# A change to a kernel

A Trainium2 kernel in Tile. Each change is traced through the code before it is run; then its result is given, and at the end why.

## The inputs

From the reference program:

~~~python
D_MODEL = 1024
BATCH = 1
SEQ = 1024
DEPTH = 1
CHUNK = 64
BAND_CHUNKS = 9
ATTN_HEADS = 8
HEAD_DIM = 64
ATTN_WIDTH = ATTN_HEADS * HEAD_DIM
POOL_WINDOWS = (2, 4, 8, 16)
POOL_GROUPS = len(POOL_WINDOWS)
POOL_WIDTH = D_MODEL // 2
POOL_GROUP_DIM = POOL_WIDTH // POOL_GROUPS
MAX_REL_DIST = 256
N_REL = 2 * MAX_REL_DIST + 1
D_FF = 2816
CONV_WIDTH = 3
N_BRANCH = 2
IN_WIDTH = 3 * ATTN_WIDTH + POOL_WIDTH + N_BRANCH * D_MODEL
EPS = 1e-6
kernel_name = "hybrid_chunk_attn_pool_sandwich"
_drawn_inputs = setup_inputs
def setup_inputs(seed: int = 0) -> dict:
    key = jax.random.key(seed)
    ks = jax.random.split(key, 20)
    f32 = jnp.float32
    def nrm(k, shape, s):
        return jax.random.normal(k, shape, f32) * s
    return {
        "x": jax.random.normal(ks[0], (BATCH, SEQ, D_MODEL), f32),
        "norm_mix_pre": 1.0 + nrm(ks[1], (DEPTH, D_MODEL), 0.05),
        "w_in": nrm(ks[2], (DEPTH, D_MODEL, IN_WIDTH), D_MODEL ** -0.5),
        "b_gate": nrm(ks[3], (DEPTH, N_BRANCH * D_MODEL), 0.01),
        "rel_bias": nrm(ks[4], (DEPTH, ATTN_HEADS, N_REL), 0.1),
        "w_attn_out": nrm(ks[5], (DEPTH, ATTN_WIDTH, D_MODEL), ATTN_WIDTH ** -0.5),
        "w_pool_group": nrm(ks[6], (DEPTH, POOL_GROUPS, POOL_GROUP_DIM, POOL_GROUP_DIM), POOL_GROUP_DIM ** -0.5),
        "pool_scale": 1.0 + nrm(ks[7], (DEPTH, POOL_WIDTH), 0.1),
        "w_pool_out": nrm(ks[8], (DEPTH, POOL_WIDTH, D_MODEL), POOL_WIDTH ** -0.5),
        "w_o": nrm(ks[9], (DEPTH, D_MODEL, D_MODEL), D_MODEL ** -0.5),
        "norm_mix_post": 1.0 + nrm(ks[10], (DEPTH, D_MODEL), 0.05),
        "norm_ffn_pre": 1.0 + nrm(ks[11], (DEPTH, D_MODEL), 0.05),
        "w_up": nrm(ks[12], (DEPTH, D_MODEL, 2 * D_FF), D_MODEL ** -0.5),
        "conv_w": nrm(ks[13], (DEPTH, CONV_WIDTH, 2 * D_FF), CONV_WIDTH ** -0.5),
        "conv_b": nrm(ks[14], (DEPTH, 2 * D_FF), 0.01),
        "w_down": nrm(ks[15], (DEPTH, D_FF, D_MODEL), D_FF ** -0.5),
        "norm_ffn_post": 1.0 + nrm(ks[16], (DEPTH, D_MODEL), 0.05),
    }
def setup_inputs(seed=0):
    import zlib
    import numpy as np
    out = dict(_drawn_inputs(seed))
    spreads = {}
    factors = {'b_gate': 8.0, 'rel_bias': 6.42, 'conv_b': 7.049}
    for name, (base, spread) in spreads.items():
        noise = np.random.default_rng([zlib.crc32(name.encode()), seed]).standard_normal(out[name].shape)
        drawn = base * np.exp(spread * noise) if base else spread * noise
        out[name] = __import__('jax').numpy.asarray(drawn.astype(out[name].dtype))
    for name, factor in factors.items():
        out[name] = (out[name] * factor).astype(out[name].dtype)
    return out
~~~

## The kernel

This version passes the check below.

~~~python
from contextlib import ExitStack
import numpy as np
import concourse.bass as bass
import concourse.tile as tile
from concourse import mybir
from concourse._compat import with_exitstack
from concourse.masks import make_identity
F32 = mybir.dt.float32
F32R = mybir.dt.float32r
AF = mybir.ActivationFunctionType
ALU = mybir.AluOpType
PSUM = bass.MemoryType.PSUM
DRAM = bass.MemoryType.DRAM
P = 128
S = 1024
D = 1024
H = 8
DH = 64
DFF = 2816
NG = DFF // P
POOL_WINDOWS = (2, 4, 8, 16)
EPS = 1e-6
C_GPRE = 0
C_BGATE = 8
C_PSCALE = 24
C_CB = 28
C_CW = 72
C_INV = 204
NCOL = 220
IN_PAIRS = (
    [(12, 13), (14, 15)]
    + [(0, 4), (1, 5), (2, 6), (3, 7)]
    + [(8, 9), (10, 11)]
    + [(16 + m, 24 + m) for m in range(8)]
)
@with_exitstack
def trunk(ctx, tc, xq, xn, w_in, cols, bias, w_ao, w_pg, w_po, w_o, gpost, w_up, w_dn, out):
    nc = tc.nc
    A, V, G = nc.scalar, nc.vector, nc.gpsimd
    const = ctx.enter_context(tc.tile_pool(name="const", bufs=1))
    rawp = ctx.enter_context(tc.tile_pool(name="rawp", bufs=5))
    wsp = ctx.enter_context(tc.tile_pool(name="wsp", bufs=5))
    dram = ctx.enter_context(tc.tile_pool(name="dram", bufs=1, space=DRAM))
    qk_d = dram.tile([4, 2, P, S], F32, name="qk_d")
    v_d = dram.tile([4, P, S], F32, name="v_d")
    sig_d = dram.tile([16, P, S], F32, name="sig_d")
    mx_d = dram.tile([4, P, S], F32, name="mx_d")
    tb_d = dram.tile([8, P, S], F32, name="tb_d")
    x1_d = dram.tile([8, P, D], F32, name="x1_d")
    g_d = dram.tile([NG, P, S], F32, name="g_d")
    cv = const.tile([P, NCOL], F32, name="cv")
    ident = const.tile([P, P], F32, name="ident")
    def raw_tile(name):
        return rawp.tile([P, 2048], F32, tag="raw", name=name)
    def split(hi, lo, src):
        A.copy(hi, src)
        V.tensor_tensor(lo, src, hi.bitcast(F32), ALU.subtract)
    def mm3(ps, wh, wl, xh, xl, start, stop):
        n = len(wh)
        for i in range(n):
            for p, (a, b) in enumerate(((wh, xh), (wh, xl), (wl, xh))):
                nc.tensor.matmul(
                    ps, a[i], b[i],
                    start=start and i == 0 and p == 0,
                    stop=stop and i == n - 1 and p == 2,
                    skip_group_check=True,
                )
    def split_w(src, name):
        wh = wsp.tile([P, 4, P], F32R, tag="wh", name=f"wh_{name}")
        wl = wsp.tile([P, 4, P], F32R, tag="wl", name=f"wl_{name}")
        split(wh, wl, src)
        return wh, wl
    def build_T(pool, q):
        T = {}
        def sp(name, src):
            hi = pool.tile([P, 4, 512], F32R, tag=f"{name}h", name=f"{name}h")
            lo = pool.tile([P, 4, 512], F32R, tag=f"{name}l", name=f"{name}l")
            for c in range(2):
                split(hi[:, 2 * c:2 * c + 2], lo[:, 2 * c:2 * c + 2], src[:, 2 * c:2 * c + 2])
            T[name] = (hi, lo)
        def sub(o, a, b, eng):
            for c in range(2):
                s = slice(2 * c, 2 * c + 2)
                eng.tensor_tensor(o[:, s], a[:, s], b[:, s], ALU.subtract)
        b11, b12, b21, b22 = q[0, 0], q[0, 1], q[1, 0], q[1, 1]
        sp("B11", b11)
        sub(b11, b12, b11, V)
        sp("T1", b11)
        sub(b12, b22, b12, V)
        sub(b11, b22, b11, V)
        sp("T2", b11)
        sp("B22", b22)
        sp("T3", b12)
        sp("B21", b21)
        sub(b21, b21, b11, V)
        sp("T4", b21)
        return T
    def strassen(raw, T, psp, tmp, name, evict):
        w = raw.rearrange("p (f q k c) -> p f q k c", f=2, q=2, k=4)
        w11, w12, w21, w22 = w[:, 0, 0], w[:, 0, 1], w[:, 1, 0], w[:, 1, 1]
        def st(n):
            return tmp.tile([P, 4, P], F32, tag="S", name=f"{n}_{name}", bufs=6)
        def pt(n):
            return tmp.tile([P, 512], F32, tag="pp", name=f"{n}_{name}", bufs=5)
        s1, s2, s3, s4 = st("s1"), st("s2"), st("s3"), st("s4")
        G.tensor_tensor(s1, w21, w22, ALU.add)
        G.tensor_tensor(s2, s1, w11, ALU.subtract)
        G.tensor_tensor(s4, w12, s2, ALU.subtract)
        G.tensor_tensor(s3, w11, w21, ALU.subtract)
        X = psp.tile([P, 512], F32, tag="X", name=f"X_{name}")
        Y = psp.tile([P, 512], F32, tag="Y", name=f"Y_{name}")
        Z = psp.tile([P, 512], F32, tag="Z", name=f"Z_{name}")
        def prod(ps, wsrc, tn, start, n):
            wh, wl = split_w(wsrc, f"{n}_{name}")
            th, tl = T[tn]
            mm3(ps, [wh[:, i] for i in range(4)], [wl[:, i] for i in range(4)],
                [th[:, i] for i in range(4)], [tl[:, i] for i in range(4)], start, True)
        p1, p5, u2 = pt("p1"), pt("p5"), pt("u2")
        prod(X, w11, "B11", True, "1")
        A.copy(p1, X)
        prod(Y, s1, "T1", True, "5")
        A.copy(p5, Y)
        prod(X, s2, "T2", False, "6")
        A.copy(u2, X)
        prod(Y, s4, "B22", False, "3")
        evict(0, 1, Y, u2)
        prod(X, s3, "T3", False, "7")
        evict(1, 1, X, p5)
        prod(Z, w12, "B21", True, "2")
        evict(0, 0, Z, p1)
        prod(X, w22, "T4", False, "4")
        evict(1, 0, X, None)
    def rstd_of(r, ssq, tmp, n):
        v = tmp.tile([P, n], F32, tag="rs_v", name="rs_v")
        s = tmp.tile([P, n], F32, tag="rs_s", name="rs_s")
        a = tmp.tile([P, n], F32, tag="rs_a", name="rs_a")
        V.tensor_scalar(v, ssq, 1.0 / D, EPS, ALU.mult, ALU.add)
        A.activation(s, v, AF.Sqrt)
        V.reciprocal(r, s)
        V.tensor_tensor(a, r, r, ALU.mult)
        V.tensor_tensor(a, a, v, ALU.mult)
        V.tensor_scalar(a, a, -0.5, 1.5, ALU.mult, ALU.add)
        V.tensor_tensor(r, r, a, ALU.mult)
    with ExitStack() as ph:
        Tp = ph.enter_context(tc.tile_pool(name="Tp1", bufs=1))
        tmp = ph.enter_context(tc.tile_pool(name="tmp1", bufs=2))
        psp = ph.enter_context(tc.tile_pool(name="ps1", bufs=2, space=PSUM))
        q = {}
        for ij in ((0, 0), (0, 1), (1, 1), (1, 0)):
            t = raw_tile("xq")
            q[ij] = t.rearrange("p (k n) -> p k n", k=4)
            nc.sync.dma_start(t, xq[ij[0], ij[1]])
            if ij == (0, 0):
                nc.sync.dma_start(cv, cols)
                w0 = raw_tile("win")
                nc.sync.dma_start(w0, w_in[0])
        make_identity(nc, ident)
        ones = const.tile([P, 1], F32, name="ones")
        G.memset(ones, 1.0)
        acc = [tmp.tile([P, 512], F32, tag="pp", bufs=5, name=f"acc{j}") for j in range(2)]
        for (i, j), t in q.items():
            for k in range(4):
                if (i, j) in ((0, 0), (0, 1)) and k == 0:
                    A.activation(acc[j], t[:, k], AF.Square)
                else:
                    sq = tmp.tile([P, 512], F32, tag="pp", bufs=5, name="sq")
                    A.activation(sq, t[:, k], AF.Square)
                    G.tensor_tensor(acc[j], acc[j], sq, ALU.add)
                c = C_GPRE + 4 * i + k
                V.tensor_scalar(t[:, k], t[:, k], cv[:, c:c + 1], None, ALU.mult)
        T = build_T(Tp, q)
        ssq = psp.tile([P, 512], F32, tag="m", name="ssq")
        for b in range(8):
            nc.tensor.matmul(ssq[:, b:b + 1], acc[b // 4][:, (b % 4) * P:(b % 4 + 1) * P], ones,
                             start=True, stop=True)
        r8 = tmp.tile([P, 8], F32, tag="r8", name="r8")
        rstd_of(r8, ssq[:, 0:8], tmp, 8)
        rstd_b = tmp.tile([P, S], F32, tag="rstd_b", name="rstd_b", bufs=1)
        for j in range(2):
            rb = tmp.tile([P, 4, P], F32, tag="pp", bufs=5, name="rb")
            V.tensor_copy(rb, r8[:, 4 * j:4 * j + 4].unsqueeze(2).to_broadcast([P, 4, P]))
            rps = psp.tile([P, 512], F32, tag="m", name="rps")
            for b in range(4):
                nc.tensor.matmul(rps[:, b * P:(b + 1) * P], rb[:, b], ident, start=True, stop=True)
            A.copy(rstd_b[:, 512 * j:512 * j + 512], rps)
        def pooled_path(u, m):
            w = POOL_WINDOWS[m]
            E = 16 + S
            src = u
            step = 1
            lo = 0
            while step < w:
                dst = tmp.tile([P, E], F32, tag="o", bufs=5, name=f"pl{m}_{step}")
                lo += step
                G.tensor_tensor(dst[:, lo:], src[:, lo:], src[:, lo - step:E - step], ALU.add)
                src = dst
                step *= 2
            pd = tmp.tile([P, S], F32, tag="o", name=f"pd{m}", bufs=5)
            V.scalar_tensor_tensor(pd, src[:, 16:], 1.0 / w, u[:, 16:], ALU.mult, ALU.subtract)
            e = w - 1
            V.tensor_tensor(pd[:, :e], src[:, 16:16 + e], cv[:, C_INV:C_INV + e], ALU.mult)
            V.tensor_tensor(pd[:, :e], pd[:, :e], u[:, 16:16 + e], ALU.subtract)
            wg = tmp.tile([P, P], F32, tag="S", bufs=6, name=f"wg{m}")
            nc.sync.dma_start(wg, w_pg[m])
            wgh = wsp.tile([P, P], F32R, tag="wh", name=f"wgh{m}")
            wgl = wsp.tile([P, P], F32R, tag="wl", name=f"wgl{m}")
            split(wgh, wgl, wg)
            mo = tmp.tile([P, S], F32, tag="o", name=f"mo{m}", bufs=5)
            for j in range(2):
                ph_, pl_ = split_w(pd[:, 512 * j:512 * j + 512].rearrange("p (a b) -> p a b", a=4), "pd")
                ph_, pl_ = ph_.rearrange("p a b -> p (a b)"), pl_.rearrange("p a b -> p (a b)")
                ps = psp.tile([P, 512], F32, tag="m", name=f"mxp{m}")
                mm3(ps, [wgh], [wgl], [ph_], [pl_], True, True)
                A.activation(mo[:, 512 * j:512 * j + 512], ps, AF.Identity,
                             scale=cv[:, C_PSCALE + m:C_PSCALE + m + 1])
            nc.sync.dma_start(mx_d[m], mo)
        for pi, (f0, f1) in enumerate(IN_PAIRS):
            if pi == 0:
                raw = w0
            else:
                raw = raw_tile("win")
                nc.sync.dma_start(raw, w_in[pi])
            isu = f0 in (12, 14)
            if isu:
                ot = []
                for f in range(2):
                    u = tmp.tile([P, 16 + S], F32, tag="o", bufs=5, name=f"u{f0 + f}")
                    G.memset(u[:, :16], 0.0)
                    ot.append(u)
                dst = [u[:, 16:] for u in ot]
            else:
                ot = [tmp.tile([P, S], F32, tag="o", name=f"o{pi}_{f}", bufs=5) for f in range(2)]
                dst = ot
            def evict(f, t, ps, add, dst=dst, fb=(f0, f1)):
                ts_ = slice(512 * t, 512 * t + 512)
                d = dst[f][:, ts_]
                src = ps
                if add is not None:
                    V.tensor_tensor(d, ps, add, ALU.add)
                    src = d
                if fb[f] < 4:
                    V.scalar_tensor_tensor(d, src, DH ** -0.5, rstd_b[:, ts_], ALU.mult, ALU.mult)
                else:
                    V.tensor_tensor(d, src, rstd_b[:, ts_], ALU.mult)
                if fb[f] >= 16:
                    c = C_BGATE + fb[f] - 16
                    A.activation(d, d, AF.Sigmoid, bias=cv[:, c:c + 1])
            strassen(raw, T, psp, tmp, f"i{pi}", evict)
            for f, fb in enumerate((f0, f1)):
                if isu:
                    pooled_path(ot[f], fb - 12)
                elif fb < 8:
                    nc.sync.dma_start(qk_d[fb % 4, fb // 4], ot[f])
                elif fb < 12:
                    nc.sync.dma_start(v_d[fb - 8], ot[f])
                else:
                    nc.sync.dma_start(sig_d[fb - 16], ot[f])
    atp = ExitStack()
    ap_ = atp.enter_context(tc.tile_pool(name="atp", bufs=1, side="right"))
    ath = ap_.tile([P, 4, S], F32R, name="ath")
    atl = ap_.tile([P, 4, S], F32R, name="atl")
    sgp = atp.enter_context(tc.tile_pool(name="sgp", bufs=2, side="right"))
    def out_block(wsrc, m, xh, xl, ps_tile, name, wp):
        wr = wp.tile([P, 4, P], F32, tag="wr", name=f"wr_{name}{m}")
        nc.sync.dma_start(wr, wsrc[m])
        wh, wl = split_w(wr, f"{name}{m}")
        r = []
        for j in range(2):
            ps = ps_tile()
            s = slice(512 * j, 512 * j + 512)
            mm3(ps, [wh[:, i] for i in range(4)], [wl[:, i] for i in range(4)],
                [xh[:, i, s] for i in range(4)], [xl[:, i, s] for i in range(4)], True, True)
            r.append((s, ps))
        return r
    with ExitStack() as ph:
        atn = ph.enter_context(tc.tile_pool(name="attn", bufs=2, side="right"))
        psS = ph.enter_context(tc.tile_pool(name="psS", bufs=2, space=PSUM))
        psT = ph.enter_context(tc.tile_pool(name="psT", bufs=1, space=PSUM))
        psf = ph.enter_context(tc.tile_pool(name="psf", bufs=2, space=PSUM))
        mxh = atn.tile([P, 4, S], F32R, name="mxh", bufs=1)
        mxl = atn.tile([P, 4, S], F32R, name="mxl", bufs=1)
        PT = []
        for i in range(2):
            pth = atn.tile([P, 6, 256], F32R, name=f"pth{i}", bufs=1)
            ptl = atn.tile([P, 6, 256], F32R, name=f"ptl{i}", bufs=1)
            for t in (pth, ptl):
                G.memset(t[:, 0, 128:256].bitcast(F32), 0.0)
                G.memset(t[:, 5, 0:128].bitcast(F32), 0.0)
            PT.append((pth, ptl))
        def f_tile():
            return psf.tile([P, 512], F32, tag="f", name="f")
        def head_pair(m):
            vt = sgp.tile([P, S], F32, tag="sg", name=f"vt{m}")
            nc.sync.dma_start(vt, v_d[m])
            vv = atn.tile([P, 8, 2, 2, DH], F32R, tag="vv", name=f"vv{m}")
            for b in range(2):
                ps = f_tile()
                for i in range(4):
                    k = 4 * b + i
                    nc.tensor.transpose(ps[:, i * P:(i + 1) * P], vt[:, k * P:(k + 1) * P], ident)
                pv = ps.rearrange("p (k h d) -> p k h d", k=4, h=2)
                hi = vv[:, 4 * b:4 * b + 4, :, 0, :]
                A.copy(hi, pv)
                V.tensor_tensor(vv[:, 4 * b:4 * b + 4, :, 1, :], pv, hi.bitcast(F32), ALU.subtract)
            return vv
        def head(h, vv):
            m, e = h // 2, h % 2
            raw = raw_tile(f"qk{h}").rearrange("p (a n) -> p a n", a=2)
            for i in range(2):
                nc.sync.dma_start(raw[64 * i:64 * i + 64],
                                  qk_d[m, :, e * 64:e * 64 + 64, :].rearrange("a p n -> p a n"))
            qs = atn.tile([P, S], F32R, tag="qs", name=f"qs{h}")
            kh = atn.tile([P, S], F32R, tag="kh", name=f"kh{h}")
            kl = atn.tile([P, S], F32R, tag="kl", name=f"kl{h}")
            A.copy(kh, raw[:, 1])
            A.copy(qs, raw[:, 0])
            V.tensor_tensor(kl, raw[:, 1], kh.bitcast(F32), ALU.subtract)
            V.tensor_tensor(qs[64:128], raw[64:128, 0], qs[64:128].bitcast(F32), ALU.subtract)
            bt = atn.tile([P, 640], F32, tag="bt", name=f"bt{h}")
            nc.sync.dma_start(bt, bias[h])
            G.memset(bt[0:64, 576:640], -1e30)
            G.memset(bt[64:128, 0:64], -1e30)
            for J in range(4):
                pth, ptl = PT[J % 2]
                for a in range(2):
                    j = 2 * J + a
                    n = min(P * (j + 1), 640)
                    k0 = max(0, P * j - 512)
                    pst = psS.tile([P, 1024], F32, tag="s", name="pst")
                    if n == 640:
                        for c in range(2):
                            for x, kk in enumerate((kh, kl)):
                                nc.tensor.matmul(
                                    pst[:, 512 * c:512 * c + 320], qs[:, j * P:(j + 1) * P],
                                    kk[:, k0 + 320 * c:k0 + 320 * c + 320],
                                    start=x == 0, stop=x == 1)
                        sv = pst.rearrange("p (c n) -> p c n", c=2)[:, :, :320]
                        bv = bt.rearrange("p (c n) -> p c n", c=2)
                    else:
                        nn = max(n, 256)
                        for x, kk in enumerate((kh, kl)):
                            nc.tensor.matmul(pst[:, :nn], qs[:, j * P:(j + 1) * P], kk[:, :nn],
                                             start=x == 0, stop=x == 1)
                        sv = pst[:, :n]
                        bv = bt[:, 640 - n:]
                    sm = atn.tile([P, 640], F32, tag="sm", name="sm")
                    so = sm.rearrange("p (c n) -> p c n", c=2) if n == 640 else sm[:, :n]
                    st = atn.tile([P, 4], F32, tag="st", name="st", bufs=4)
                    V.tensor_tensor_reduce(so, sv, bv, -1.0, 3e38, ALU.add, ALU.min, st[:, 0:1])
                    pe = atn.tile([P, 640], F32, tag="pe", name="pe", bufs=3)
                    A.activation(pe[:, :n], sm[:, :n], AF.Exp, scale=-1.0, bias=st[:, 0:1],
                                 accum_out=st[:, 1:2])
                    V.reciprocal(st[:, 2:3], st[:, 1:2])
                    V.tensor_scalar(pe[:, :n], pe[:, :n], st[:, 2:3], None, ALU.mult)
                    tp = psT.tile([P, 1024], F32, tag="t", name="tp")
                    nb = n // P
                    for b in range(nb):
                        nc.tensor.transpose(tp[:, b * P:(b + 1) * P], pe[:, b * P:(b + 1) * P], ident)
                    s0 = 4 + a - (nb - 1)
                    tv = tp[:, :n].rearrange("p (b q) -> p b q", b=nb)
                    hi = pth[:, s0:s0 + nb, a * P:(a + 1) * P]
                    A.copy(hi, tv)
                    V.tensor_tensor(ptl[:, s0:s0 + nb, a * P:(a + 1) * P], tv, hi.bitcast(F32),
                                    ALU.subtract)
                slots = [s for s in range(6) if 2 * J - 4 + s >= 0]
                f = f_tile()
                for s in slots:
                    kb = 2 * J - 4 + s
                    for x, t in enumerate((pth, ptl)):
                        nc.tensor.matmul(f[:, :256], vv[:, kb, e].rearrange("p a d -> p (a d)"),
                                         t[:, s], start=s == slots[0] and x == 0,
                                         stop=s == slots[-1] and x == 1)
                r = slice(64 * e, 64 * e + 64)
                o = slice(64 - 64 * e, 128 - 64 * e)
                sm2 = atn.tile([P, 256], F32, tag="sm2", name="sm2")
                A.copy(sm2[r], f[o, :256])
                V.tensor_tensor(sm2[r], f[r, :256], sm2[r], ALU.add)
                qsl = slice(256 * J, 256 * J + 256)
                A.copy(ath[r, m, qsl], sm2[r])
                V.tensor_tensor(atl[r, m, qsl], sm2[r], ath[r, m, qsl].bitcast(F32), ALU.subtract)
        def yb_block(m):
            sg = sgp.tile([P, S], F32, tag="sg", name=f"sgb{m}")
            nc.sync.dma_start(sg, sig_d[8 + m])
            for s, ps in out_block(w_po, m, mxh, mxl, f_tile, "yb", sgp):
                V.tensor_tensor(sg[:, s], ps, sg[:, s], ALU.mult)
            nc.sync.dma_start(tb_d[m], sg)
        for h in range(H):
            if h % 2 == 0:
                vv = head_pair(h // 2)
            head(h, vv)
            if h == 0:
                for m in range(4):
                    mr = sgp.tile([P, S], F32, tag="sg", name=f"mr{m}")
                    nc.sync.dma_start(mr, mx_d[m])
                    split(mxh[:, m], mxl[:, m], mr)
            yb_block(h)
    mixp = ExitStack()
    mp = mixp.enter_context(tc.tile_pool(name="mixp", bufs=1))
    mixh = mp.tile([P, 8, S], F32R, name="mixh")
    mixl = mp.tile([P, 8, S], F32R, name="mixl")
    wopa = mixp.enter_context(tc.tile_pool(name="wopa", bufs=4))
    with ExitStack() as ph:
        psy = ph.enter_context(tc.tile_pool(name="psy", bufs=4, space=PSUM))
        yp = ph.enter_context(tc.tile_pool(name="yp", bufs=2, side="right"))
        for m in range(8):
            sg = yp.tile([P, S], F32, tag="sga", name=f"sga{m}")
            nc.sync.dma_start(sg, sig_d[m])
            tb = yp.tile([P, S], F32, tag="tb", name=f"tb{m}")
            nc.sync.dma_start(tb, tb_d[m])
            for s, ps in out_block(w_ao, m, ath, atl,
                                   lambda: psy.tile([P, 512], F32, tag="y", name="y"), "ya", sgp):
                V.tensor_tensor(sg[:, s], ps, sg[:, s], ALU.mult)
                V.tensor_tensor(tb[:, s], sg[:, s], tb[:, s], ALU.add)
                split(mixh[:, m, s], mixl[:, m, s], tb[:, s])
    atp.close()
    wopb = mixp.enter_context(tc.tile_pool(name="wopb", bufs=4))
    wo = []
    for k2 in range(4):
        raw = raw_tile(f"wo{k2}")
        nc.sync.dma_start(raw.rearrange("p (k n) -> p k n", k=2),
                          w_o[2 * k2:2 * k2 + 2].rearrange("k p n -> p k n"))
        for k in range(2):
            wop = wopa if k2 < 2 else wopb
            hi = wop.tile([P, D], F32R, tag="woh", name=f"woh{2 * k2 + k}")
            lo = wop.tile([P, D], F32R, tag="wol", name=f"wol{2 * k2 + k}")
            split(hi, lo, raw[:, k * D:(k + 1) * D])
            wo.append((hi, lo))
    q = {(i, j): raw_tile(f"h2_{i}{j}").rearrange("p (k n) -> p k n", k=4)
         for i, j in ((0, 0), (1, 0), (0, 1), (1, 1))}
    with ExitStack() as ph:
        tmp = ph.enter_context(tc.tile_pool(name="tmp4", bufs=2, side="right"))
        psw = ph.enter_context(tc.tile_pool(name="psw", bufs=3, space=PSUM))
        pst4 = ph.enter_context(tc.tile_pool(name="pst4", bufs=1, space=PSUM))
        gp = tmp.tile([P, D], F32, name="gp", bufs=1)
        gf = tmp.tile([P, D], F32, name="gf", bufs=1)
        nc.sync.dma_start(gp, gpost[0:1].to_broadcast([P, D]))
        nc.sync.dma_start(gf, gpost[1:2].to_broadcast([P, D]))
        for t in range(8):
            xt = tmp.tile([P, D], F32, tag="xt", name=f"xt{t}")
            nc.sync.dma_start(xt, xn[t])
            ps = psw.tile([P, D], F32, tag="wo", name=f"wops{t}")
            sl = slice(t * P, t * P + P)
            for k in range(8):
                for x, (a, b) in enumerate(((mixh, 0), (mixh, 1), (mixl, 0))):
                    for c in range(2):
                        nc.tensor.matmul(ps[:, 512 * c:512 * c + 512], a[:, k, sl],
                                         wo[k][b][:, 512 * c:512 * c + 512],
                                         start=k == 0 and x == 0, stop=k == 7 and x == 2)
            st = tmp.tile([P, 4], F32, tag="st4", name=f"st{t}")
            x1 = tmp.tile([P, D], F32, tag="x1", name=f"x1_{t}")
            A.activation(x1, ps, AF.Square, accum_out=st[:, 0:1])
            rstd_of(st[:, 1:2], st[:, 0:1], tmp, 1)
            V.scalar_tensor_tensor(x1, ps, st[:, 1:2], gp, ALU.mult, ALU.mult)
            V.tensor_tensor(x1, x1, xt, ALU.add)
            nc.sync.dma_start(x1_d[t], x1)
            A.activation(xt, x1, AF.Square, accum_out=st[:, 2:3])
            rstd_of(st[:, 3:4], st[:, 2:3], tmp, 1)
            V.scalar_tensor_tensor(xt, x1, st[:, 3:4], gf, ALU.mult, ALU.mult)
            tp = pst4.tile([P, D], F32, tag="tp4", name=f"tp{t}")
            for b in range(8):
                nc.tensor.transpose(tp[:, b * P:(b + 1) * P], xt[:, b * P:(b + 1) * P], ident)
            js = slice((t % 4) * P, (t % 4) * P + P)
            for i in range(2):
                A.copy(q[i, t // 4][:, :, js],
                       tp[:, 512 * i:512 * i + 512].rearrange("p (k n) -> p k n", k=4))
    mixp.close()
    with ExitStack() as ph:
        Tp = ph.enter_context(tc.tile_pool(name="Tp5", bufs=1))
        tmp = ph.enter_context(tc.tile_pool(name="tmp5", bufs=2))
        psp = ph.enter_context(tc.tile_pool(name="ps5", bufs=2, space=PSUM))
        T = build_T(Tp, q)
        for g in range(NG):
            raw = raw_tile(f"wup{g}")
            nc.sync.dma_start(raw, w_up[g])
            hu = []
            for f in range(2):
                u = tmp.tile([P, 2 + S], F32, tag="hu", name=f"hu{g}_{f}", bufs=3)
                G.memset(u[:, :2], 0.0)
                hu.append(u)
            def evict(f, t, ps, add, hu=hu):
                d = hu[f][:, 2 + 512 * t:514 + 512 * t]
                if add is None:
                    A.copy(d, ps)
                else:
                    V.tensor_tensor(d, ps, add, ALU.add)
            strassen(raw, T, psp, tmp, f"u{g}", evict)
            hc = []
            for f in range(2):
                b = g + NG * f
                c = tmp.tile([P, S], F32, tag="hc", name=f"hc{g}_{f}", bufs=3)
                A.activation(c, hu[f][:, 2:], AF.Identity, scale=cv[:, C_CW + 88 + b:C_CW + 89 + b],
                             bias=cv[:, C_CB + b:C_CB + b + 1])
                for i in range(2):
                    V.scalar_tensor_tensor(c, hu[f][:, i:i + S], cv[:, C_CW + 44 * i + b:C_CW + 44 * i + b + 1],
                                           c, ALU.mult, ALU.add)
                hc.append(c)
            A.activation(hc[1], hc[1], AF.Gelu_apprx_tanh)
            V.tensor_tensor(hc[0], hc[0], hc[1], ALU.mult)
            nc.sync.dma_start(g_d[g], hc[0])
    with ExitStack() as ph:
        gpl = ph.enter_context(tc.tile_pool(name="gpl", bufs=24))
        wdp = ph.enter_context(tc.tile_pool(name="wdp", bufs=4))
        tmp = ph.enter_context(tc.tile_pool(name="tmp6", bufs=2))
        psd = ph.enter_context(tc.tile_pool(name="psd", bufs=4, space=PSUM))
        gp = tmp.tile([P, D], F32, name="gp6", bufs=1)
        nc.sync.dma_start(gp, gpost[2:3].to_broadcast([P, D]))
        CH = 2
        for hh in range(2):
            pss = [psd.tile([P, D], F32, tag="dn", name=f"dn{hh}_{t}") for t in range(4)]
            for k2 in range(NG // CH):
                raw = raw_tile(f"wd{hh}_{k2}")
                nc.sync.dma_start(raw.rearrange("p (k n) -> p k n", k=2),
                                  w_dn[2 * k2:2 * k2 + 2].rearrange("k p n -> p k n"))
                wd, gg = [], []
                for k in range(2):
                    kt = 2 * k2 + k
                    hi = wdp.tile([P, D], F32R, tag="wdh", name=f"wdh{hh}_{kt}")
                    lo = wdp.tile([P, D], F32R, tag="wdl", name=f"wdl{hh}_{kt}")
                    split(hi, lo, raw[:, k * D:(k + 1) * D])
                    wd.append((hi, lo))
                    gr = tmp.tile([P, 512], F32, tag="gr", name=f"gr{hh}_{kt}", bufs=3)
                    nc.sync.dma_start(gr, g_d[kt][:, 512 * hh:512 * hh + 512])
                    gh = gpl.tile([P, 512], F32R, tag="gh", name=f"gh{hh}_{kt}")
                    gl = gpl.tile([P, 512], F32R, tag="gl", name=f"gl{hh}_{kt}")
                    split(gh, gl, gr)
                    gg.append((gh, gl))
                for t in range(4):
                    sl = slice(t * P, t * P + P)
                    for k in range(2):
                        kt = 2 * k2 + k
                        for x, (a, b) in enumerate(((0, 0), (0, 1), (1, 0))):
                            for c in range(2):
                                nc.tensor.matmul(
                                    pss[t][:, 512 * c:512 * c + 512], gg[k][a][:, sl],
                                    wd[k][b][:, 512 * c:512 * c + 512],
                                    start=kt == 0 and x == 0, stop=kt == NG - 1 and x == 2)
            for t in range(4):
                tt = 4 * hh + t
                ps = pss[t]
                x1 = tmp.tile([P, D], F32, tag="x16", name=f"x16_{tt}")
                nc.sync.dma_start(x1, x1_d[tt])
                st = tmp.tile([P, 4], F32, tag="st6", name=f"st6_{tt}")
                o = tmp.tile([P, D], F32, tag="o6", name=f"o6_{tt}")
                A.activation(o, ps, AF.Square, accum_out=st[:, 0:1])
                rstd_of(st[:, 1:2], st[:, 0:1], tmp, 1)
                V.scalar_tensor_tensor(o, ps, st[:, 1:2], gp, ALU.mult, ALU.mult)
                V.tensor_tensor(o, o, x1, ALU.add)
                nc.sync.dma_start(out[tt], o)
def _layout(inp):
    a = {k: np.asarray(v) for k, v in inp.items()}
    x = a["x"][0]
    r = {}
    r["xq"] = x.T.reshape(2, 4, P, 2, 512).transpose(0, 3, 2, 1, 4).reshape(2, 2, P, 2048)
    r["xn"] = x.reshape(8, P, D)
    def pairs(w, pr):
        nb = w.shape[1] // P
        w = w.reshape(2, 4, P, nb, P)
        w = w[:, :, :, np.array(pr)]
        return w.transpose(3, 2, 4, 0, 1, 5).reshape(len(pr), P, 2048)
    r["w_in"] = pairs(a["w_in"][0], IN_PAIRS)
    inv = np.broadcast_to((1.0 / np.arange(1, 17)).astype(np.float32)[:, None], (16, P))
    cw = a["conv_w"][0].reshape(3 * 44, P)
    r["cols"] = np.concatenate([
        a["norm_mix_pre"][0].reshape(8, P), a["b_gate"][0].reshape(16, P),
        a["pool_scale"][0].reshape(4, P), a["conv_b"][0].reshape(44, P), cw, inv], 0).T
    idx = np.clip(np.arange(P)[:, None] + 512 - np.arange(640)[None, :], -256, 256) + 256
    r["bias"] = a["rel_bias"][0][:, idx]
    def blocks(w):
        return w.reshape(4, P, 8, P).transpose(2, 1, 0, 3)
    r["w_ao"] = blocks(a["w_attn_out"][0])
    r["w_pg"] = a["w_pool_group"][0]
    r["w_po"] = blocks(a["w_pool_out"][0])
    r["w_o"] = a["w_o"][0].reshape(8, P, D)
    r["gpost"] = np.concatenate([a["norm_mix_post"], a["norm_ffn_pre"], a["norm_ffn_post"]], 0)
    r["w_up"] = pairs(a["w_up"][0], [(i, NG + i) for i in range(NG)])
    r["w_dn"] = a["w_down"][0].reshape(NG, P, D)
    return {k: np.ascontiguousarray(v) for k, v in r.items()}
def kernel(**inputs):
    import concourse.bacc as bacc
    from concourse.bass_utils import run_bass_kernel_spmd
    nc = bacc.Bacc("TRN2", target_bir_lowering=False, num_devices=1, dynamic_dma_scratch_size=1024)
    arrays, args = {}, []
    for name, a in _layout(inputs).items():
        arrays[f"in_{name}"] = a
        args.append(nc.dram_tensor(f"in_{name}", a.shape, mybir.dt.from_np(a.dtype),
                                   kind="ExternalInput").ap())
    args.append(nc.dram_tensor("out_0_dram", (8, P, D), F32, kind="ExternalOutput").ap())
    with tile.TileContext(nc) as tc:
        trunk(tc, *args)
    r = run_bass_kernel_spmd(nc, [arrays], core_ids=[0])
    return r.results[0]["out_0_dram"].reshape(1, S, D)
~~~

## The check

Each version is built for the chip and then run in the instruction-level simulator with its race detector on. The run must end, and the outputs must be finite and agree with the reference within bounds. A version can fail by a data race, a semaphore race, a deadlock, NaN or inf, wrong values, a read of memory that it has not written, or a refusal by the build. The simulator fills memory that was never written with NaN and refuses most reads of bytes that still belong to an earlier tile. Tile gives a tile its slot at its first write; tiles of one tag take their slots in the order in which the code first writes them, while other ready work may be reordered; a deadlock over slots is found when the kernel is built.

## Change 1, to the kernel above

~~~diff
--- before.py
+++ after.py
@@ -28,8 +28,8 @@
 C_INV = 204
 NCOL = 220
 IN_PAIRS = (
-    [(12, 13), (14, 15)]
-    + [(0, 4), (1, 5), (2, 6), (3, 7)]
+    [(0, 4), (1, 5), (2, 6), (3, 7)]
+    + [(12, 13), (14, 15)]
     + [(8, 9), (10, 11)]
     + [(16 + m, 24 + m) for m in range(8)]
 )
@@ -38,8 +38,8 @@
     nc = tc.nc
     A, V, G = nc.scalar, nc.vector, nc.gpsimd
     const = ctx.enter_context(tc.tile_pool(name="const", bufs=1))
-    rawp = ctx.enter_context(tc.tile_pool(name="rawp", bufs=5))
-    wsp = ctx.enter_context(tc.tile_pool(name="wsp", bufs=5))
+    rawp = ctx.enter_context(tc.tile_pool(name="rawp", bufs=6))
+    wsp = ctx.enter_context(tc.tile_pool(name="wsp", bufs=4))
     dram = ctx.enter_context(tc.tile_pool(name="dram", bufs=1, space=DRAM))
     qk_d = dram.tile([4, 2, P, S], F32, name="qk_d")
     v_d = dram.tile([4, P, S], F32, name="v_d")
@@ -52,9 +52,9 @@
     ident = const.tile([P, P], F32, name="ident")
     def raw_tile(name):
         return rawp.tile([P, 2048], F32, tag="raw", name=name)
-    def split(hi, lo, src):
+    def split(hi, lo, src, eng=None):
         A.copy(hi, src)
-        V.tensor_tensor(lo, src, hi.bitcast(F32), ALU.subtract)
+        (eng or V).tensor_tensor(lo, src, hi.bitcast(F32), ALU.subtract)
     def mm3(ps, wh, wl, xh, xl, start, stop):
         n = len(wh)
         for i in range(n):
@@ -65,10 +65,10 @@
                     stop=stop and i == n - 1 and p == 2,
                     skip_group_check=True,
                 )
-    def split_w(src, name):
+    def split_w(src, name, eng=None):
         wh = wsp.tile([P, 4, P], F32R, tag="wh", name=f"wh_{name}")
         wl = wsp.tile([P, 4, P], F32R, tag="wl", name=f"wl_{name}")
-        split(wh, wl, src)
+        split(wh, wl, src, eng)
         return wh, wl
     def build_T(pool, q):
         T = {}
@@ -99,7 +99,7 @@
         w = raw.rearrange("p (f q k c) -> p f q k c", f=2, q=2, k=4)
         w11, w12, w21, w22 = w[:, 0, 0], w[:, 0, 1], w[:, 1, 0], w[:, 1, 1]
         def st(n):
-            return tmp.tile([P, 4, P], F32, tag="S", name=f"{n}_{name}", bufs=6)
+            return tmp.tile([P, 4, P], F32, tag="S", name=f"{n}_{name}", bufs=5)
         def pt(n):
             return tmp.tile([P, 512], F32, tag="pp", name=f"{n}_{name}", bufs=5)
         s1, s2, s3, s4 = st("s1"), st("s2"), st("s3"), st("s4")
@@ -192,7 +192,7 @@
             while step < w:
                 dst = tmp.tile([P, E], F32, tag="o", bufs=5, name=f"pl{m}_{step}")
                 lo += step
-                G.tensor_tensor(dst[:, lo:], src[:, lo:], src[:, lo - step:E - step], ALU.add)
+                V.tensor_tensor(dst[:, lo:], src[:, lo:], src[:, lo - step:E - step], ALU.add)
                 src = dst
                 step *= 2
             pd = tmp.tile([P, S], F32, tag="o", name=f"pd{m}", bufs=5)
@@ -200,7 +200,7 @@
             e = w - 1
             V.tensor_tensor(pd[:, :e], src[:, 16:16 + e], cv[:, C_INV:C_INV + e], ALU.mult)
             V.tensor_tensor(pd[:, :e], pd[:, :e], u[:, 16:16 + e], ALU.subtract)
-            wg = tmp.tile([P, P], F32, tag="S", bufs=6, name=f"wg{m}")
+            wg = tmp.tile([P, P], F32, tag="S", bufs=5, name=f"wg{m}")
             nc.sync.dma_start(wg, w_pg[m])
             wgh = wsp.tile([P, P], F32R, tag="wh", name=f"wgh{m}")
             wgl = wsp.tile([P, P], F32R, tag="wl", name=f"wgl{m}")
@@ -214,6 +214,7 @@
                 A.activation(mo[:, 512 * j:512 * j + 512], ps, AF.Identity,
                              scale=cv[:, C_PSCALE + m:C_PSCALE + m + 1])
             nc.sync.dma_start(mx_d[m], mo)
+        later = []
         for pi, (f0, f1) in enumerate(IN_PAIRS):
             if pi == 0:
                 raw = w0
@@ -246,9 +247,12 @@
                     c = C_BGATE + fb[f] - 16
                     A.activation(d, d, AF.Sigmoid, bias=cv[:, c:c + 1])
             strassen(raw, T, psp, tmp, f"i{pi}", evict)
+            for a in later:
+                pooled_path(*a)
+            later = []
             for f, fb in enumerate((f0, f1)):
                 if isu:
-                    pooled_path(ot[f], fb - 12)
+                    later.append((ot[f], fb - 12))
                 elif fb < 8:
                     nc.sync.dma_start(qk_d[fb % 4, fb // 4], ot[f])
                 elif fb < 12:
@@ -260,10 +264,10 @@
     ath = ap_.tile([P, 4, S], F32R, name="ath")
     atl = ap_.tile([P, 4, S], F32R, name="atl")
     sgp = atp.enter_context(tc.tile_pool(name="sgp", bufs=2, side="right"))
-    def out_block(wsrc, m, xh, xl, ps_tile, name, wp):
+    def out_block(wsrc, m, xh, xl, ps_tile, name, wp, eng=None):
         wr = wp.tile([P, 4, P], F32, tag="wr", name=f"wr_{name}{m}")
         nc.sync.dma_start(wr, wsrc[m])
-        wh, wl = split_w(wr, f"{name}{m}")
+        wh, wl = split_w(wr, f"{name}{m}", eng)
         r = []
         for j in range(2):
             ps = ps_tile()
@@ -275,7 +279,7 @@
     with ExitStack() as ph:
         atn = ph.enter_context(tc.tile_pool(name="attn", bufs=2, side="right"))
         psS = ph.enter_context(tc.tile_pool(name="psS", bufs=2, space=PSUM))
-        psT = ph.enter_context(tc.tile_pool(name="psT", bufs=1, space=PSUM))
+        psT = ph.enter_context(tc.tile_pool(name="psT", bufs=2, space=PSUM))
         psf = ph.enter_context(tc.tile_pool(name="psf", bufs=2, space=PSUM))
         mxh = atn.tile([P, 4, S], F32R, name="mxh", bufs=1)
         mxl = atn.tile([P, 4, S], F32R, name="mxl", bufs=1)
@@ -292,7 +296,7 @@
         def head_pair(m):
             vt = sgp.tile([P, S], F32, tag="sg", name=f"vt{m}")
             nc.sync.dma_start(vt, v_d[m])
-            vv = atn.tile([P, 8, 2, 2, DH], F32R, tag="vv", name=f"vv{m}")
+            vv = rawp.tile([P, 8, 2, 2, DH], F32R, tag="raw", name=f"vv{m}")
             for b in range(2):
                 ps = f_tile()
                 for i in range(4):
@@ -315,13 +319,14 @@
             A.copy(kh, raw[:, 1])
             A.copy(qs, raw[:, 0])
             V.tensor_tensor(kl, raw[:, 1], kh.bitcast(F32), ALU.subtract)
-            V.tensor_tensor(qs[64:128], raw[64:128, 0], qs[64:128].bitcast(F32), ALU.subtract)
+            G.tensor_tensor(qs[64:128], raw[64:128, 0], qs[64:128].bitcast(F32), ALU.subtract)
             bt = atn.tile([P, 640], F32, tag="bt", name=f"bt{h}")
             nc.sync.dma_start(bt, bias[h])
             G.memset(bt[0:64, 576:640], -1e30)
             G.memset(bt[64:128, 0:64], -1e30)
             for J in range(4):
                 pth, ptl = PT[J % 2]
+                pes = []
                 for a in range(2):
                     j = 2 * J + a
                     n = min(P * (j + 1), 640)
@@ -343,45 +348,66 @@
                                              start=x == 0, stop=x == 1)
                         sv = pst[:, :n]
                         bv = bt[:, 640 - n:]
-                    sm = atn.tile([P, 640], F32, tag="sm", name="sm")
+                    sm = atn.tile([P, 640], F32, tag="sm", name="sm", bufs=3)
                     so = sm.rearrange("p (c n) -> p c n", c=2) if n == 640 else sm[:, :n]
                     st = atn.tile([P, 4], F32, tag="st", name="st", bufs=4)
                     V.tensor_tensor_reduce(so, sv, bv, -1.0, 3e38, ALU.add, ALU.min, st[:, 0:1])
-                    pe = atn.tile([P, 640], F32, tag="pe", name="pe", bufs=3)
+                    pe = atn.tile([P, 640], F32, tag="pe", name="pe", bufs=4)
                     A.activation(pe[:, :n], sm[:, :n], AF.Exp, scale=-1.0, bias=st[:, 0:1],
                                  accum_out=st[:, 1:2])
                     V.reciprocal(st[:, 2:3], st[:, 1:2])
-                    V.tensor_scalar(pe[:, :n], pe[:, :n], st[:, 2:3], None, ALU.mult)
-                    tp = psT.tile([P, 1024], F32, tag="t", name="tp")
-                    nb = n // P
-                    for b in range(nb):
-                        nc.tensor.transpose(tp[:, b * P:(b + 1) * P], pe[:, b * P:(b + 1) * P], ident)
-                    s0 = 4 + a - (nb - 1)
-                    tv = tp[:, :n].rearrange("p (b q) -> p b q", b=nb)
-                    hi = pth[:, s0:s0 + nb, a * P:(a + 1) * P]
-                    A.copy(hi, tv)
-                    V.tensor_tensor(ptl[:, s0:s0 + nb, a * P:(a + 1) * P], tv, hi.bitcast(F32),
-                                    ALU.subtract)
+                    G.tensor_scalar(pe[:, :n], pe[:, :n], st[:, 2:3], None, ALU.mult)
+                    pes.append((pe, n // P))
+                fl = [t.rearrange("p s q -> p (s q)") for t in (pth, ptl)]
+                (pa, na), (pb, nb) = pes
+                sa, sb = 5 - na, 6 - nb
+                if J == 0:
+                    banks = [[(pa, 0, 1, sa, 0), (pb, 0, 2, sb, 1)]]
+                elif J == 1:
+                    banks = [[(pa, 0, 3, sa, 0)], [(pb, 0, 4, sb, 1)]]
+                else:
+                    banks = [[(pa, 1, 4, 1, 0)], [(pa, 0, 1, 0, 0), (pb, 0, 1, 1, 1)], [(pb, 1, 4, 2, 1)]]
+                for runs in banks:
+                    tp = psT.tile([P, 512], F32, tag="t", name="tp")
+                    c = 0
+                    for pe, b0, n, s0, a in runs:
+                        for b in range(b0, b0 + n):
+                            nc.tensor.transpose(tp[:, c * P:(c + 1) * P], pe[:, b * P:(b + 1) * P], ident)
+                            c += 1
+                    if J >= 2 and len(runs) == 2:
+                        moves = [(0, 2, [t[:, 0:768].rearrange("p (b q) -> p b q", b=2)[:, :, :P] for t in fl])]
+                    else:
+                        moves, c = [], 0
+                        for pe, b0, n, s0, a in runs:
+                            moves.append((c, n, [t[:, s0:s0 + n, a * P:(a + 1) * P] for t in (pth, ptl)]))
+                            c += n
+                    for c, n, (hi, lo) in moves:
+                        tv = tp[:, c * P:(c + n) * P].rearrange("p (b q) -> p b q", b=n)
+                        A.copy(hi, tv)
+                        V.tensor_tensor(lo, tv, hi.bitcast(F32), ALU.subtract)
+                if J % 2 == 0:
+                    f = f_tile()
                 slots = [s for s in range(6) if 2 * J - 4 + s >= 0]
-                f = f_tile()
+                fo = f[:, 256 * (J % 2):256 * (J % 2) + 256]
                 for s in slots:
                     kb = 2 * J - 4 + s
                     for x, t in enumerate((pth, ptl)):
-                        nc.tensor.matmul(f[:, :256], vv[:, kb, e].rearrange("p a d -> p (a d)"),
+                        nc.tensor.matmul(fo, vv[:, kb, e].rearrange("p a d -> p (a d)"),
                                          t[:, s], start=s == slots[0] and x == 0,
                                          stop=s == slots[-1] and x == 1)
+                if J % 2 == 0:
+                    continue
                 r = slice(64 * e, 64 * e + 64)
                 o = slice(64 - 64 * e, 128 - 64 * e)
-                sm2 = atn.tile([P, 256], F32, tag="sm2", name="sm2")
-                A.copy(sm2[r], f[o, :256])
-                V.tensor_tensor(sm2[r], f[r, :256], sm2[r], ALU.add)
-                qsl = slice(256 * J, 256 * J + 256)
-                A.copy(ath[r, m, qsl], sm2[r])
-                V.tensor_tensor(atl[r, m, qsl], sm2[r], ath[r, m, qsl].bitcast(F32), ALU.subtract)
+                sm2 = atn.tile([P, 512], F32, tag="sm2", name="sm2")
+                A.copy(sm2[r], f[o])
+                V.tensor_tensor(sm2[r], f[r], sm2[r], ALU.add)
+                qsl = slice(256 * J - 256, 256 * J + 256)
+                split(ath[r, m, qsl], atl[r, m, qsl], sm2[r], G)
         def yb_block(m):
             sg = sgp.tile([P, S], F32, tag="sg", name=f"sgb{m}")
             nc.sync.dma_start(sg, sig_d[8 + m])
-            for s, ps in out_block(w_po, m, mxh, mxl, f_tile, "yb", sgp):
+            for s, ps in out_block(w_po, m, mxh, mxl, f_tile, "yb", sgp, G):
                 V.tensor_tensor(sg[:, s], ps, sg[:, s], ALU.mult)
             nc.sync.dma_start(tb_d[m], sg)
         for h in range(H):
@@ -392,7 +418,7 @@
                 for m in range(4):
                     mr = sgp.tile([P, S], F32, tag="sg", name=f"mr{m}")
                     nc.sync.dma_start(mr, mx_d[m])
-                    split(mxh[:, m], mxl[:, m], mr)
+                    split(mxh[:, m], mxl[:, m], mr, G)
             yb_block(h)
     mixp = ExitStack()
     mp = mixp.enter_context(tc.tile_pool(name="mixp", bufs=1))
~~~

### Trace

1. The diff, hunk by hunk.
   - `IN_PAIRS`: query/key pairs come first, pool pairs become pi 4 and 5.
   - `rawp` 5 to 6 slots, `wsp` 5 to 4.
   - `split`, `split_w` and `out_block` gain `eng`.
   - Tag "S" goes from 6 to 5 slots, in `st` and `wg`.
   - The `pl` chain moves from `G` to `V`.
   - `later` delays `pooled_path` by one pair. Its tiles use tag "o", `bufs=5`.
   - `psT` 1 to 2 slots, with tiles of [P,512].
   - `vv` moves to tag "raw"; `qs` lower half, `pe` scaling and some splits move to `G`.
   - `sm` 3 slots, `pe` 4 slots; transposes are regrouped as `banks` and `moves`; `f` is shared by two J; `sm2` is 512 wide.

2. `IN_PAIRS`: do weights and indices still agree? `_layout` builds `w_in` from the same list, `w0` is still `w_in[0]`, and `evict` uses `fb`, not `pi`. Pair 0 is now (0, 4) with `isu` false, which uses plain `o` tiles. Agreement holds.

3. Space in phase 1, in bytes per partition.
   - rawp 6*8192 = 49152; wsp 4*4096 = 16384; Tp1 7*2*8192 = 114688.
   - S 10240, pp 10240, o 5*4160 = 20800, rstd_b 4096.
   - const 896+512+32 = 1440; r8 and the rs tiles about 256.
   - The total is 227296. The SBUF page of the Trainium skill gives 224 KiB active, 229376, less descriptor scratch. The kernel asks for 1024 of scratch, leaving 228352. It fits by about 1 KiB if that request is the whole reserve.

4. Later phases. Base const+raw+wsp = 66976.
   - Attention: ath/atl/sgp 45056 and attn 32768+24576+24576+5120+7680+128+10240+4096 = 109184, total 221216.
   - The w_ao phase: base 66976 + mix 65536 + wopa 32768 + 45056 + 16384 = 226720.
   - The w_o phase: 66976+65536+65536 plus about 24832 = 222880.
   - The up phase: 66976+114688+45152 = 226816.
   - The down phase: 66976+98304+32768+26880 = 224928.
   - All are below 228352. PSUM in attention: psS 2*2 + psT 2*1 + psf 2*1 = 8 banks, exactly full.

5. Tag "S" with 5 slots: can `s1`..`s4` plus `wg` stall for ever? Four `st` tiles are read only by later `G` ops and `split_w`, none of which needs an "S" tile beyond these four, so each pair's tiles retire. `wg` is read by `split` alone. `wsp` with 4 slots: one `wh`/`wl` pair per product, while `pooled_path` holds `wgh` across two `pd` splits, making 2 live at a time. This closes.

6. Tag "o", the delayed pool path. Quoted writers: `u = tmp.tile([P, 16 + S], F32, tag="o", bufs=5, ...)` followed at once by `G.memset(u[:, :16], 0.0)`. Run by hand:
   - pi 0 to 3: two `o` tiles each, read by `evict` in place and by a store to `qk_d`; they free themselves.
   - pi 4, pair (12, 13): u12 and u13 are written. After `strassen`, `later` is empty, then becomes [(u12,0), (u13,1)]. Nothing has read the tiles for the pool yet, so both stay live. 2 slots.
   - pi 5, pair (14, 15): u14 and u15 are written by their memsets and by `evict`. Their readers run at pi 6. 4 slots live.
   - Still in pi 5, `pooled_path(u12, 0)`: w = 2, so the loop runs once; `dst` is pl0_1, the fifth slot.
   - Next `pd = tmp.tile([P, S], F32, tag="o", name=f"pd{m}", bufs=5)`, first written by `V.scalar_tensor_tensor(pd, src[:, 16:], 1.0 / w, u[:, 16:], ...)`. That is a sixth slot.

7. Can any of the five be free when pd0 is first written?
   - u12 is read by that very instruction, and again by `V.tensor_tensor(pd[:, :e], pd[:, :e], u[:, 16:16 + e], ...)`.
   - pl0_1 is `src` of that instruction and of the next one.
   - u13 is read in `pooled_path(u13, 1)`, whose first tile pl1_1 comes after pd0 and mo0 in the tag's order.
   - u14 and u15 are read by the pool calls of pi 6, later still.
   So could a reorder help? Tiles of a tag are first written in code order, so u14 and u15 cannot yield to pd0, and no release can come before pd0's write. pd0 waits for a release that depends on pd0 itself.

8. Was this tight before? Formerly `pooled_path` ran in the same pair: u12, u13, pl0_1, pd0 and mo0 make 5, and for m = 3 the chain frees each older tile; u14 and u15 did not yet exist. The two extra live tiles are the difference. Nothing in the diff raises `bufs` on tag "o".

9. Remaining places, attention.
   - `G` operands: `qs`, `raw`, `pe`, `st`, `sm2`, `mr`, `wr` are all SBUF, so the rule that GpSimd cannot touch PSUM is kept. The splits that read `tv` stay on `A` and `V`.
   - `banks` at J >= 2: 3, 2 and 3 blocks, at most 512 columns in each tile. At J = 0, 1+2 blocks; at J = 1, 3 and then 4.
   - The strided move `t[:, 0:768]` with b=2 has starts 0 (slot 0, a=0) and 384 (slot 1, a=1), matching `(pa,0,1,0,0)` and `(pb,0,1,1,1)`.
   - The memset zero blocks, slot 0 right and slot 5 left, are never overwritten: pb reaches slots 1 to 5 at a=1, pa slots 0 to 4 at a=0.
   - `f`: the second group's `start` clears the bank's bits, as the PSUM page states, yet the first group has already finished and its data stays. Both halves are read after odd J.
   - `vv` in tag "raw": one `vv` plus qk tiles within 6 slots, and the last reader of `vv` ends with its head pair. This closes.

10. Weighing. Space is close but adds up within the limit; operands and indices hold. The slot shortage on tag "o" is fixed by code order, independent of timing, and occurs at pair pi 5 when the slots are allotted, before any value is computed. The forecast is a deadlock found when the kernel is built: pd0 needs a sixth slot while u12, u13, u14, u15 and pl0_1 hold all five.

Verdict before the run: it deadlocks (chance of passing: 3 in 100).

### Result

The version deadlocked.

~~~text
DeadlockException: Deadlock detected!
Tile pd0_1102 (needed by I-1103, InstTensorScalarPtr from kernel.py::199) is waiting for a slot of tag 'o' of pool 'tmp1' (bufs=5); all of that tag's slots are held by pl0_1_1100, u12_818, u13_820, u14_960, u15_962.
Tile wg2_1316 (needed by I-1317, InstDMACopy from kernel.py::204) is waiting for a slot of tag 'S' of pool 'tmp1' (bufs=5); all of that tag's slots are held by s1_i6_1170, s2_i6_1171, s3_i6_1172, s4_i6_1173, wg1_1140.
Tile win_2108 (needed by I-2109, InstDMACopy from kernel.py::223) is waiting for a slot of tag 'raw' of pool 'rawp' (bufs=6); all of that tag's slots are held by win_1166, win_1382, win_1524, win_1670, win_1816, win_1962.
If the tiles on a line above must be live at the same time, raise bufs= for their tag or give some of them another tag.
  line 614, in kernel: with tile.TileContext(nc) as tc:
~~~

## Trying a fix

Steps 6 and 7 found it: pd0_1102 needs a sixth 'o' slot in 'tmp1' (bufs=5), behind u12_818, u13_820, u14_960, u15_962 and pl0_1_1100. Separated pool pairs, with ordinary stores before delayed pools, keep five enough; the 'S' and 'raw' waits likely follow.

~~~diff
--- before.py
+++ after.py
@@ -30,6 +30,5 @@
 IN_PAIRS = (
     [(0, 4), (1, 5), (2, 6), (3, 7)]
-    + [(12, 13), (14, 15)]
-    + [(8, 9), (10, 11)]
+    + [(12, 13), (8, 9), (14, 15), (10, 11)]
     + [(16 + m, 24 + m) for m in range(8)]
 )
@@ -248,7 +247,5 @@
                     A.activation(d, d, AF.Sigmoid, bias=cv[:, c:c + 1])
             strassen(raw, T, psp, tmp, f"i{pi}", evict)
-            for a in later:
-                pooled_path(*a)
-            later = []
+            due, later = later, []
             for f, fb in enumerate((f0, f1)):
                 if isu:
@@ -260,4 +257,6 @@
                 else:
                     nc.sync.dma_start(sig_d[fb - 16], ot[f])
+            for a in due:
+                pooled_path(*a)
     atp = ExitStack()
     ap_ = atp.enter_context(tc.tile_pool(name="atp", bufs=1, side="right"))
~~~

Each value pair stores its two outputs before the delayed pool work, so u12, u13, pl0_1 and pd0 need four slots; the longer chains for u14 and u15 also peak at four. Weights follow IN_PAIRS, and no buffer grows. The tight 227296-byte total and the regrouped attention code remain unproved, but both add up, so a pass is likely. Chance of passing: 85 in 100.

The patched version passed the check.

The run confirms that the patched version builds and agrees with the reference in the simulator; it was not run on a chip. The patch cures the fault for the check and keeps the one-pair delay. It gives up running the two pool pairs back to back. The new order of `IN_PAIRS` and the move of the delayed calls behind the stores were tested only together, so neither is proven alone.

## Why change 1 failed

The rule is that a tile waits at its first write until a slot of its tag is free, and tiles of one tag take their slots in code order. It comes from the text of the check, and the message shows the wait. A tile can free nothing for the waiting write while one of its readers is that write itself, or has to write or use a tile that takes its slot after it. Here `u12` and `pl0_1` are read by the write of `pd0`, and the readers of `u13`, `u14` and `u15` write tiles that come after `pd0` in the tag.

Before the change these lines were protected because `pooled_path(ot[f], fb - 12)` ran in the same trip that wrote its `u` tiles, so the next pool pair's `u` tiles had not yet been written.

On a chip. The build stops while the instructions are being ordered, so no program exists and nothing reaches a chip.

The trace in hindsight. The forecast of a deadlock was right; steps 6 and 7 decided it and hold.

Step 5 says "so each pair's tiles retire". That did not hold in this run: tag "S" was full while wg2 waited. That is a consequence of the stalled pool path rather than a separate fault, since the patched version passes with tag "S" still at 5 slots.

Step 8's "u12, u13, pl0_1, pd0 and mo0 make 5" counts the tiles written, not those that must be live together. u12 and pl0_1 have their last readers before mo0 is first written, so the old peak there was four. Two more `u` tiles make the six that do not fit.

Step 9 is false in "`banks` at J >= 2: 3, 2 and 3 blocks": `(pa, 1, 4, 1, 0)` and `(pb, 1, 4, 2, 1)` each carry n = 4, so the tiles hold 4, 2 and 4 blocks. Its limit of 512 columns still holds, since 4 blocks of 128 fill it exactly.

The message of the failed run said nothing of the space in steps 3 and 4. The patched version changes no pool or tile size, so its pass shows that the allocation fits, though not that each total is exact.

To carry over. When a change delays the readers of tiles into a later loop trip, count the live tiles of that tag at the first write of each later tile, including the tiles that the later trips write before those readers, and compare with `bufs`.
